# A change to a kernel

A Trainium2 kernel in Tile. Each change is traced through the code before it is run; then its result is given, and at the end why.

## The inputs

From the reference program:

~~~python
D_MODEL = 2048
BATCH = 1
SEQ = 512
DEPTH = 1
GRID_W = 64
CTX_LEN = 256
EPS = 1e-6
ATT_HEADS = 16
ATT_KV_HEADS = 4
HEAD_DIM = 64
D_ATT = ATT_HEADS * HEAD_DIM
D_KV = ATT_KV_HEADS * HEAD_DIM
WINDOW = 128
BLOCK = 128
ROPE_THETA = 10000.0
SSD_HEADS = 16
SSD_HEAD_DIM = 64
D_SSD = SSD_HEADS * SSD_HEAD_DIM
SSD_GROUPS = 4
SSD_HPG = SSD_HEADS // SSD_GROUPS
D_STATE = 128
D_XBC = D_SSD + 2 * SSD_GROUPS * D_STATE
CONV_W = 3
CHUNK = 128
D_MIX = D_ATT + D_SSD
N_IN = 2 * D_ATT + 2 * D_KV + D_SSD + D_XBC + 2 * SSD_HEADS
SPLIT_IDX = (D_ATT, D_ATT + D_KV, D_ATT + 2 * D_KV, 2 * D_ATT + 2 * D_KV, 2 * D_ATT + 2 * D_KV + D_SSD, 2 * D_ATT + 2 * D_KV + D_SSD + D_XBC, 2 * D_ATT + 2 * D_KV + D_SSD + D_XBC + SSD_HEADS)
_first_inputs = first_inputs
_narrow_inputs = first_inputs
CHUNK_2 = 64
NORM_EPS = 1e-6
A_HEADS = 12
A_HEAD_DIM = 64
A_WIDTH = A_HEADS * A_HEAD_DIM
DECAY_LORA = 96
ICLR_LORA = 96
VRES_LORA = 64
GATE_LORA = 256
A_GN_EPS = 64e-5
LRU_C = 8.0
def setup_inputs(seed=0):
    out = dict(first_inputs(seed))
    for name, value in second_inputs(seed + 1).items():
        if name != "x":
            out[name + "_2"] = value
    return out
def setup_inputs(seed=0):
    import zlib
    import numpy as np
    out = dict(_drawn_inputs(seed))
    spreads = {}
    factors = {'d_skip': 8.0}
    for name, (base, spread) in spreads.items():
        noise = np.random.default_rng([zlib.crc32(name.encode()), seed]).standard_normal(out[name].shape)
        drawn = base * np.exp(spread * noise) if base else spread * noise
        out[name] = jnp.asarray(drawn.astype(out[name].dtype))
    for name, factor in factors.items():
        out[name] = (out[name] * factor).astype(out[name].dtype)
    return out
~~~

## The kernel

This version passes the check below. Parts that the changes do not touch are left out, as marked.

~~~python
from contextlib import ExitStack
import numpy as np
import concourse.bass as bass
import concourse.tile as tile
from concourse import mybir
F32 = mybir.dt.float32
F32R = mybir.dt.float32r
BF16 = mybir.dt.bfloat16
AF = mybir.ActivationFunctionType
ALU = mybir.AluOpType
AX = mybir.AxisListType
PSUM = bass.MemoryType.PSUM
DRAM = bass.MemoryType.DRAM
D = 2048
NX = 512
NCTX = 256
KT = 16
TMP = 6
LX, LM, LA = 6, 5, 100
def shape_tables():
    f = np.float32
    p = np.arange(128)
# ... lines 23 to 39 left out
        at = (pos // 64 if d % 64 < 32 else pos % 64).astype(f)
# ... lines 41 to 62 left out
    t["invf"] = np.tile(inv, 4)[:, None].astype(f)
    lg = np.log1p(-np.exp2(-5.0 - np.arange(6, dtype=f))).astype(f)
    same = (p[:, None] // 64 == p[None, :] // 64)
# ... lines 66 to 81 left out
TABLES = shape_tables()
class Kernel:
    def __init__(self, tc, a, out):
        self.tc = tc
        self.nc = tc.nc
        self.a = a
        self.out = out
        self.n = 0
        self.fs = None
    def pool(self, name, bufs, **k):
        return self.tc.tile_pool(name=name, bufs=bufs, reuse_waits="tile", **k)
    def t(self, pool, shape, dt, tag):
        self.n += 1
        x = pool.tile(shape, dt, name=f"{tag}_{self.n}", tag=tag)
        return x
    def mm(self, out, l, r, start=True, stop=True, more=False):
        self.nc.tensor.matmul(out, lhsT=l, rhs=r, start=start, stop=stop, skip_group_check=more)
    def tr(self, out, x):
        n = x.shape[0]
        self.nc.tensor.transpose(out, x, self.ident[0:n, 0:n])
    def act(self, out, x, func, **k):
        self.nc.scalar.activation(out, x, func, **k)
    def tt(self, out, x, y, op, e=None):
        (e or self.nc.vector).tensor_tensor(out=out, in0=x, in1=y, op=op)
    def ts(self, out, x, s1, op0, s2=None, op1=None, e=None):
        e = e or self.nc.vector
        if s2 is None:
            e.tensor_scalar(out=out, in0=x, scalar1=s1, scalar2=None, op0=op0)
        else:
            e.tensor_scalar(out=out, in0=x, scalar1=s1, scalar2=s2, op0=op0, op1=op1)
    def stt(self, out, x, s, y, op0, op1):
        self.nc.vector.scalar_tensor_tensor(out=out, in0=x, scalar=s, in1=y, op0=op0, op1=op1)
    def split(self, h, l, x):
        self.nc.scalar.copy(h, x)
        self.tt(l, x, h.bitcast(F32), ALU.subtract)
# ... lines 117 to 153 left out
    def four(self, dt):
        return self.t(self.op, [128, 4, 512], dt, "op")
    def acc(self):
        return self.t(self.pa, [128, 512], F32, "acc")
    def psm(self):
        return self.t(self.pm, [128, 512], F32, "acc" if self.pm is self.pa else "psm")
    def columns(self, pool, specs, tag):
        nc = self.nc
        at = {}
# ... lines 163 to 188 left out
        return out, at
    def rsq(self, out, s, n, eps):
        self.ts(out, s, 1.0 / n, ALU.mult, eps, ALU.add)
        self.tt(out, out, self.mhalf[0:out.shape[0], 0:1].to_broadcast(list(out.shape)), ALU.pow, self.nc.gpsimd)
    def spread(self, ps, s, n):
        for i in range(n):
            self.mm(ps[:, i * 128:(i + 1) * 128], s[:, i:i + 1].to_broadcast([128, 128]), self.ident)
# ... lines 196 to 198 left out
            def pool(name, bufs, **k):
                return es.enter_context(self.pool(name, bufs, **k))
# ... lines 201 to 214 left out
    def constants(self):
        nc, c = self.nc, self.cst
        self.ones = self.t(c, [128, 128], F32, "ones")
        nc.vector.memset(self.ones, 1.0)
        self.mhalf = self.t(c, [128, 1], F32, "mhalf")
        nc.vector.memset(self.mhalf, -0.5)
    def table(self, pool, name):
        x = self.t(pool, list(TABLES[name].shape), F32, name)
        self.nc.scalar.dma_start(out=x, in_=self.a["table_" + name])
        return x
# ... lines 225 to 235 left out
        xs = [self.four(F32) for _ in range(3)]
        cs = [self.four(F32).rearrange("p j (s t) -> p (j s) t", s=2)]
# ... lines 238 to 301 left out
            def shifts(fg):
                return self.mod(wm, lead2, [fg * 512, D + fg * 512], wmp, 2, nc.sync)
# ... lines 304 to 430 left out
    def conv3(self, P, u, n, f):
        q = self.q1
        w = [self.p1[:, q[s] + f:q[s] + f + 1] for s in ("conv_w0", "conv_w1", "conv_w2", "conv_b")]
        u = u[:, 0:n]
        self.ts(u, P[:, 0:n], w[0], ALU.mult, w[3], ALU.add)
        self.stt(u, P[:, 1:n + 1], w[1], u, ALU.mult, ALU.add)
        self.stt(u, P[:, 2:n + 2], w[2], u, ALU.mult, ALU.add)
        self.act(P[:, 0:n], u, AF.Tanh)
        self.stt(u, P[:, 0:n], 1.0, u, ALU.add, ALU.mult)
    def padded(self, pool, px, pc):
        nc = self.nc
        P = self.t(pool, [128, 772], F32, "P")
        nc.vector.memset(P[:, 0:1], 0.0)
        nc.vector.memset(P[:, 513:514], 0.0)
        nc.vector.memset(P[:, 770:771], 0.0)
        nc.scalar.copy(P[:, 1:513], px)
        if pc is not None:
            nc.vector.tensor_copy(P[:, 514:770], pc)
        return P
    def ssd_group(self, g, ready, pp, p1, p2, dtT, ath, atl, ex, wd, dsk):
# ... lines 451 to 461 left out
        XB = self.t(p1, [128, 6, 384], F32, "XB")
# ... lines 463 to 491 left out
        def h4(v):
            return v.rearrange("p (h e) -> p h e", h=4)
        def added(t, dirs):
            XW = self.t(p1, [128, 2, 256], F32, "XW")
            for d in dirs:
                self.tt(h4(XW[:, d, :]), h4(XB[:, t, 0:256]),
                        wd[:, t, d * 16 + g * 4:d * 16 + g * 4 + 4].unsqueeze(2).to_broadcast([128, 4, 64]), ALU.mult)
            ps = self.psm()
            lo, hi = dirs[0] * 256, dirs[-1] * 256 + 256
            self.mm(ps[:, lo:hi], XB[:, t, 256:384], XW.rearrange("p d e -> p (d e)")[:, lo:hi])
            return ps
        def total(t, d):
            o = 64 + d * 16 + g * 4
            return ex[:, t, o:o + 4].unsqueeze(2).to_broadcast([128, 4, 64])
        S = [self.t(p1, [128, 2, 256], F32, f"S{c}") for c in range(4)]
# ... lines 507 to 522 left out
        XW = self.t(p1, [128, 2, 256], F32, "XW")
        self.tt(h4(XW[:, 0, :]), h4(S[1][:, 1, :]), total(1, 1), ALU.mult)
        self.tt(S[0][:, 1, :], S[0][:, 1, :], XW[:, 0, :], ALU.add)
        for c in range(4):
            tk = slice(c * 128, c * 128 + 128)
            seg = self.psm()
            for i, (mask, far, o) in enumerate(((self.le, self.gtr, 0), (self.ge, self.ltr, 16))):
                for v in (ath, atl):
                    A = self.t(self.p4, [128, 4, 128], F32R, "A")
# ... lines 532 to 534 left out
            W = self.t(p1, [128, 4, 128], F32, "W")
# ... lines 536 to 543 left out
            E = self.t(p2, [128, 4, 128], F32, "E")
# ... lines 545 to 564 left out
    def silu2(self, out, x):
        self.act(out, x, AF.Tanh, scale=0.5)
        self.stt(out, out, 1.0, x, ALU.add, ALU.mult)
# ... lines 568 to 610 left out
    def heads(self):
# ... lines 612 to 617 left out
        for f0, n in thirds:
# ... lines 619 to 623 left out
        p1 = self.att_pool.__enter__()
# ... lines 625 to 631 left out
        for f0, n in thirds:
# ... lines 633 to 643 left out
        for f0, n in thirds:
            ps = [self.acc() for _ in range(n)]
            self.block(w_in, [(1536 + f0 * 128, n * 128)], KT, [(ps[j], "f", j * 128, opx, True, True) for j in range(n)])
            for j in range(n):
                f = f0 + j
                s = self.t(pg, [128, NX], F32, "sl")
                self.silu2(s, ps[j])
                o = self.oT[:, f, :]
                self.stt(o, s, 0.5, o, ALU.mult, ALU.mult)
                self.squares(self.sqa, o, f == 0, s)
    def squares(self, acc, x, first, s):
        if first:
            self.act(acc, x, AF.Square)
        else:
            self.act(s, x, AF.Square)
            self.tt(acc, acc, s, ALU.add)
    def token_rsq(self, pool, acc, n, eps, tag):
        ps = self.psm()
        for i in range(4):
            self.mm(ps[:, i:i + 1], acc[:, i * 128:(i + 1) * 128], self.ones[:, 0:1])
        r = self.t(pool, [128, 4], F32, tag)
        self.rsq(r, ps[:, 0:4], n, eps)
        return r
    def token_row(self, pool, r, tag):
        ps = self.psm()
        self.spread(ps, r, 4)
        R = self.t(pool, [128, NX], F32, tag)
        self.nc.vector.tensor_copy(R, ps)
        return R
    def rope(self, pool, out, x, cos, sin):
        ps = self.psm()
        self.mm(ps, self.rot, x)
        t = self.t(pool, [128, NX], F32, "ropet")
        self.tt(t, ps, sin, ALU.mult)
        self.tt(out, x, cos, ALU.mult)
        self.tt(out, out, t, ALU.add)
    def attend(self, qr, p0, p2, p3):
# ... lines 681 to 687 left out
        for m in (self.gt, self.lt):
            b = self.t(p0, [128, 128], BF16, f"far{len(far)}")
            self.ts(b, m, -1e30, ALU.mult)
            far.append(b)
        kr = [None, None]
        def prepare(kvh):
            kp, e = kvh // 2, kvh % 2
            V = self.t(p0, [128, 6, 64], F32, f"V{e}")
# ... lines 696 to 700 left out
            KH = self.t(p0, [128, NX + NCTX], F32R, f"KH{e}")
            KL = self.t(p0, [128, NX + NCTX], F32R, f"KL{e}")
# ... lines 703 to 707 left out
            QS = self.four(F32R)
# ... lines 709 to 719 left out
        for kvh in range(4):
            for qb in range(4):
                self.attend_block(kvh, qb, *ready[kvh], sink, identb, far, p0, p2, p3)
            if kvh < 2:
                ready.append(prepare(kvh + 2))
    def attend_block(self, kvh, qb, K, QS, V, sink, identb, far, p0, p2, p3):
        nc = self.nc
        KH, KL = K
        tk = slice(qb * 128, qb * 128 + 128)
        lo, hi = max(qb - 1, 0), min(qb + 1, 3)
        xs = list(range(lo, hi + 1))
        two = len(xs) == 3
        mx = self.t(p2, [128, 4], F32, "mx")
        sums = self.t(p2, [128, 2, 4], F32, "sums")
        def masked(ps, b):
            if b == qb:
                return
            self.mm(ps, identb, far[0] if b < qb else far[1], False, False)
        if two:
# ... lines 739 to 745 left out
            PX = self.t(p2, [128, 512], F32, "PX")
            nc.scalar.copy(PX, last)
            m2 = self.t(p2, [128, 4], F32, "m2")
            nc.vector.tensor_reduce(out=m2, in_=PX.rearrange("p (h k) -> p h k", h=4), axis=AX.X, op=ALU.max)
            self.tt(m2, m2, sink[:, kvh * 4:kvh * 4 + 4], ALU.max)
        else:
            m2 = sink[:, kvh * 4:kvh * 4 + 4]
        c = slice(256 + lo * 128, 512 + lo * 128)
        P = []
        for h in range(4):
# ... lines 756 to 759 left out
            self.mm(s[:, 256:512], qh, KH[:, c], False, False)
            for i, b in enumerate(xs[0:2]):
                masked(s[:, 256 + i * 128:384 + i * 128], b)
            self.mm(s[:, 256:512], qh, KL[:, c], False, True)
            m = mx[:, h:h + 1]
            nc.vector.tensor_reduce(out=m, in_=s, axis=AX.X, op=ALU.max)
            self.ts(m, m, m2[:, h:h + 1], ALU.max, -1.0, ALU.mult)
            p = self.t(p3, [128, 512], F32, "P")
            self.act(p, s, AF.Exp, bias=m, accum_out=sums[:, 0, h:h + 1])
            P.append(p)
            if two:
                p = PX[:, h * 128:h * 128 + 128]
                self.act(p, p, AF.Exp, bias=m, accum_out=sums[:, 1, h:h + 1])
        es = self.t(p2, [128, 4], F32, "es")
        self.tt(es, sink[:, kvh * 4:kvh * 4 + 4], mx, ALU.add)
# ... lines 775 to 784 left out
        for n in range(2 + len(xs)):
# ... lines 786 to 790 left out
            PT = self.t(p2, [128, 4, 128], F32, "PT")
            nc.scalar.copy(PT.rearrange("p h q -> p (h q)"), ps)
            for e in range(2):
                self.mm(o[e * 64:e * 64 + 64, 0:256], V[:, vb, :],
                        PT.rearrange("p (j e) q -> p e j q", e=2)[:, e], n == 0, n == len(xs) + 1)
        nc.scalar.copy(self.oT[:, kvh * 2:kvh * 2 + 2, tk], o[:, 0:256].rearrange("p (j q) -> p j q", j=2))
    def merge(self):
# ... lines 798 to 800 left out
        with self.pool("mg1", 1) as p1, self.pool("mg2", 2) as p2:
            for half, acc, g in ((1, self.sqs, "ssd_g"), (0, self.sqa, "att_g")):
                r = self.token_rsq(p1, acc, 1024, 1e-6, "r")
                R = self.token_row(p1, r, f"R{half}")
                for f in range(8):
                    if f % 4 == 0:
                        h4, l4 = self.four(F32R), self.four(F32R)
                    if half:
                        y = self.t(p2, [128, NX], F32, "ym")
                        nc.sync.dma_start(out=y, in_=self.ysd[f])
# ... lines 811 to 815 left out
                    self.split(h, l, y)
                    ops[half * 8 + f] = (h, l)
        self.gate_pool.__exit__(None, None, None)
        self.att_pool.__exit__(None, None, None)
        self.xg = self.t(self.dr, [KT, 128, NX], F32, "xgd")
        self.q1f = self.q1["fin_g"]
        self.z2 = []
        w = a["w_out"][0]
        self.scale_pool = self.pool("scales", 1, side="right")
        self.scales = self.scale_pool.__enter__()
        with self.pool("wo1", 1) as p1, self.pool("wo2", 2) as p2:
            s1 = self.t(p1, [128, NX], F32, "s1")
            s2 = self.t(p1, [128, NX], F32, "s2")
            for b in range(4):
# ... lines 830 to 835 left out
                for j in range(4):
# ... lines 837 to 839 left out
                    c = self.q1f + f
                    s = self.t(p2, [128, NX], F32, "sq")
                    self.squares(s1, x1, f == 0, s)
                    self.ts(x1, x1, self.p1[:, c:c + 1], ALU.mult)
                    self.squares(s2, x1, f == 0, s)
                    c = self.q1["norm1_g"] + f
                    self.ts(z[:, j, :], x1, self.p1[:, c:c + 1], ALU.mult)
                    self.split(h4[:, j, :], l4[:, j, :], z[:, j, :])
                    self.z2.append((h4[:, j, :], l4[:, j, :]))
                nc.sync.dma_start(out=self.xg[b * 4:b * 4 + 4].rearrange("k p t -> p k t"), in_=xr)
            c = self.scales
            r1 = self.token_rsq(c, s1, D, 1e-6, "r1")
            q = self.t(c, [128, 4], F32, "rq")
            self.tt(q, r1, r1, ALU.mult)
# ... lines 854 to 857 left out
            self.r12 = self.t(c, [128, 4], F32, "r12")
            self.rsq(self.r12, q, D, 1e-6)
            self.tt(self.r12, self.r12, r1, ALU.mult)
            self.r1 = r1
            self.R12 = self.token_row(c, self.r12, "R12")
    def mod(self, wm, pool, cols, raws, step, e):
        nc = self.nc
        ps = self.acc()
        for k in range(0, KT, step):
            raw = []
            for c0 in cols:
                w = self.t(raws, [128, step, 512], F32, "wm")
                self.mod_load = e.dma_start(out=w, in_=wm[k * 128:(k + step) * 128, c0:c0 + 512].rearrange("(k p) c -> p k c", p=128))
                raw.append(w)
            for kk in range(step):
                n = k + kk
                for i, w in enumerate(raw):
                    g = 32 * (i + 2 * (n % 2))
                    self.mm(ps[g:g + 32, :], self.cs[:, n, :], w[:, kk, :], start=(n < 2), stop=(n >= KT - 2))
        row = self.t(pool, [128, 2, 256], F32, "XW").rearrange("p a b -> p (a b)")
        nc.scalar.copy(row, ps)
# ... lines 879 to 884 left out
    def project2(self, strips, rows):
        n = len(rows)
        ps = [self.acc() for _ in range(n)]
        jobs, o = [], 0
        for j, (i, m) in enumerate(rows):
            jobs.append((ps[j][0:m], "f", o, self.z2, True, True))
            o += m
        self.block(self.a["w_in_2"][0], strips, KT, jobs)
        for j, (i, m) in enumerate(rows):
            t = self.t(self.st, [128, NX], F32, "st")
            self.tt(t[0:m], ps[j][0:m], self.R12[0:m], ALU.mult)
            self.nc.sync.dma_start(out=self.pr[i][0:m], in_=t[0:m])
    def block2(self):
# ... lines 898 to 901 left out
        LORA, R, K, V, XB, QC, KC = 0, 4, 10, 16, 22, 26, 29
        self.psum_pools(3, 1, 2, 2)
        with self.pool("st", 3) as self.st, self.pool("b2", 1) as self.b2:
            b2 = self.b2
            for name in ("blk", "half", "causal", "rot2", "invf", "kdecay", "cdecay"):
                setattr(self, name, self.table(b2, name))
            self.ident2 = self.t(b2, [128, 64], F32, "ident2")
            self.tt(self.ident2, self.ident[:, 0:64], self.ident[:, 64:128], ALU.add)
            mu = a["tshift_mu_2"][0]
            with self.pool("row", 1) as self.rowp:
                self.p2, self.q2 = self.columns(b2, [
                    ("mu", mu[0:2304], 128), ("mu_w", mu[2304:2400], 96), ("mu_a", mu[2400:2496], 96), ("mu_g", mu[2496:2752], 128),
# ... lines 914 to 933 left out
            self.ts(nl, self.p2[:, q:q + 4], -1.0, ALU.mult)
            with self.pool("spl", 1) as spl:
                self.softplus(spl, self.lam8, nl)
            self.ts(self.lam8, self.lam8, -8.0, ALU.mult)
            def pair(p):
                self.project2([(p * 128, 128), (768 + p * 128, 128), (1536 + p * 128, 128)],
                              [(R + p, 128), (K + p, 128), (V + p, 128)])
            def rows(c0, n, i):
                self.project2([(c0, n * 128)], [(i + j, 128) for j in range(n)])
            with self.pool("rw1", 1) as w1, self.pool("rw2", 2) as w2, self.pool("rwt", TMP) as wt:
                def scan(p):
                    self.pm = self.prp
                    P = self.rwkv_prep(p, w1, w2, wt, R, K, V)
                    self.pm = self.prs
                    self.rwkv_inverse(p, P, w1, w2)
                    self.rwkv_scan(p, P, w1, w2)
                    self.pm = self.pmx
# ... lines 951 to 961 left out
                scan(2)
                with self.pool("lru", 1) as lru:
                    self.lru(lru, XB)
                self.project2([(4032, 128), (4160, 256)], [(QC + 2, 128), (KC, 128), (KC + 1, 128)])
                pair(3)
                scan(3)
                self.values(lambda: self.project2([(4416, 128)], [(KC + 2, 128)]))
                with self.pool("ang", 1) as ang:
                    cos, sin = self.angles(ang, ang)
                    self.turned(ang, QC, KC, cos, sin)
                pair(4)
                scan(4)
                with self.pool("ret", 1) as ret:
                    self.retention(ret, QC, KC, [0, 1, 2])
                pair(5)
# ... lines 977 to 992 left out
    def psum_pools(self, na, nm, nx=0, ns=0):
        if self.psums:
            self.psums.close()
        self.psums = ExitStack()
        e = self.psums.enter_context
        self.pa = e(self.pool("pa", na, space=PSUM))
        self.pm = self.prp = e(self.pool("pm", nm, space=PSUM))
        if nx:
            self.pmx = e(self.pool("px", nx, space=PSUM))
        if ns:
            self.prs = e(self.pool("ps", ns, space=PSUM))
# ... lines 1004 to 1018 left out
    def shifted(self, wt, out, i, m, mu):
        nc = self.nc
        P = self.t(wt, [128, 520], F32, "tmp")
        nc.vector.memset(P[0:m, 0:1], 0.0)
        nc.sync.dma_start(out=P[0:m, 1:513], in_=self.pr[i][0:m])
        nc.scalar.mul(out, P[0:m, 1:513], self.mu1[0:m, mu:mu + 1])
        self.stt(out, P[0:m, 0:NX], self.p2[0:m, mu:mu + 1], out, ALU.mult, ALU.add)
    def sigmoid(self, out, x, bias=None):
        if bias is None:
            self.act(out, x, AF.Tanh, scale=0.5)
        else:
            self.act(out, x, AF.Tanh, scale=0.5, bias=bias)
        self.ts(out, out, 0.5, ALU.mult, 0.5, ALU.add)
    def rwkv_lora(self, wt, L):
# ... lines 1033 to 1035 left out
        for j in range(4):
# ... lines 1037 to 1044 left out
            if j < 2:
                self.lo.append(x)
            else:
                nc.sync.dma_start(out=self.gd[j - 2], in_=x)
    def tmp(self, wt):
        return self.t(wt, [128, 520], F32, "tmp")[:, 0:NX]
    def reload(self, wt, src):
        x = self.t(wt, [128, NX], F32, "rel")
        self.nc.sync.dma_start(out=x, in_=src)
        return x
    def rwkv_inverse(self, p, P, w1, w2):
        nc = self.nc
        M = P["M"].rearrange("p c h t -> p (c h) t")
# ... lines 1058 to 1062 left out
        A = big[64:128, 0:256].rearrange("p (i j) -> p i j", i=16)
        T = big[64:128, 256:512].rearrange("p (i j) -> p i j", i=16)
# ... lines 1065 to 1080 left out
        TQ = big[0:64, 1024:1536].rearrange("p (u t) -> p u t", u=16)
        X = big[0:64, 1536:2048].rearrange("p (u t) -> p u t", u=16)
# ... lines 1083 to 1108 left out
    def rwkv_prep(self, p, w1, w2, wt, R, K, V):
        nc, q, a = self.nc, self.q2, self.a
        def col(name, j=p):
            return self.p2[:, q[name] + j:q[name] + j + 1]
# ... lines 1113 to 1117 left out
        self.mm(ps, lw[0:96, 0, :], x)
        cs = self.tmp(wt)
        self.act(cs, ps, AF.Tanh, scale=0.5, bias=col("w0"))
        c1 = -0.5 * float(np.exp(-0.5))
        self.ts(cs, cs, c1, ALU.mult, c1, ALU.add)
        cum = self.tmp(wt)
        for c in range(8):
            o = slice(c * 64, c * 64 + 64)
            nc.vector.tensor_tensor_scan(out=cum[:, o], data0=self.ones[:, 0:64], data1=cs[:, o], initial=0.0, op0=ALU.mult, op1=ALU.add)
        EC = self.t(wt, [128, 520], F32, "tmp").rearrange("p (c t) -> p c t", c=8)
        nc.vector.memset(EC[:, :, 0:1], 1.0)
# ... lines 1129 to 1131 left out
        PL = self.t(w2, [128, 8], F32, "PL")
# ... lines 1133 to 1141 left out
        self.ts(kk, k, col("k_k"), ALU.mult)
        sq = self.tmp(wt)
        self.act(sq, kk, AF.Square)
        ps = self.psm()
        for j in range(4):
            self.mm(ps[:, 2 * j:2 * j + 2], sq[:, j * 128:j * 128 + 128], self.half)
        rn = self.t(w2, [128, 8], F32, "rn")
        self.ts(rn, ps[:, 0:8], 1e-24, ALU.max)
# ... lines 1150 to 1156 left out
        BK = [self.t(w1, [128, 4, 2, 64], F32, f"BK{h}") for h in range(2)]
        KRt = self.four(F32)
        KR = KRt.rearrange("p a b -> p (a b)")[:, 0:1024].rearrange("p (c s t) -> p c s t", c=8, s=2)
        BKT = KRt.rearrange("p a b -> p (a b)")[:, 1024:2048].rearrange("p (c f) -> p c f", c=8)
        def ch(x):
            return x.rearrange("p (c t) -> p c t", c=8)
# ... lines 1163 to 1174 left out
        M = M4.rearrange("p a b -> p (a b)").rearrange("p (c h t) -> p c h t", c=8, h=2)
# ... lines 1176 to 1199 left out
        SV = self.t(w2, [128, 8, 128], F32, "SV")
# ... lines 1201 to 1206 left out
    def rwkv_scan(self, p, P, w1, w2):
# ... lines 1208 to 1217 left out
        XK = [P["big"][0:64, 1024:2048].rearrange("p (c h t) -> p c h t", c=4, h=2), self.t(w1, [64, 4, 2, 128], F32, "XK")]
        for g in range(2):
            cs = slice(4 * g, 4 * g + 4)
            for h in range(2):
                nc.scalar.copy(XK[g][:, :, h, 0:64], kt[hr[h], cs, :])
                nc.scalar.copy(XK[g][:, :, h, 64:128], xv[hr[h], cs, :])
        self.tt(KR[:, :, 0, :], self.ident2.unsqueeze(1).to_broadcast([128, 8, 64]),
                PL.unsqueeze(2).to_broadcast([128, 8, 64]), ALU.mult, nc.gpsimd)
        for g in range(2):
            cs = slice(4 * g, 4 * g + 4)
            wu = self.psm().rearrange("p (c t) -> p c t", c=4)
            for c in range(4):
                for h in range(2):
                    self.mm(wu[hr[h], c, :], Tp[:, (4 * g + c) * 2 + h, :], XK[g][:, c, h, :])
            for h in range(2):
                nc.scalar.mul(XK[g][:, :, h, 0:64], wu[hr[h], :, 0:64], -1.0)
                self.ts(SV[0:64, cs, hr[h]], wu[hr[h], :, 64:128], -1.0, ALU.mult)
            fq = self.psm().rearrange("p (c s t) -> p c s t", c=4, s=2)
            for c in range(4):
                for h in range(2):
                    W = XK[g][:, c, h, 0:64]
                    self.mm(fq[hr[h], c, 0, :], W, BKT[0:64, 4 * g + c, hr[h]])
                    self.mm(fq[hr[h], c, 1, :], W, M[0:64, 4 * g + c, h, 64:128])
            self.tt(KR[:, cs], KR[:, cs], fq, ALU.add)
        zb = self.psm().rearrange("p (c t) -> p c t", c=8)
        for c in range(7):
            for h in range(2):
                self.mm(zb[hr[h], c, :], BKT[:, c, hr[h]], SV[:, c, hr[h]])
        S = self.t(w1, [128, 7, 64], F32, "S")
# ... lines 1247 to 1277 left out
        nc.sync.dma_start(out=self.ym[p], in_=y)
    def group_norm(self, pool, x, n, d, eps, tag, sq):
        nc = self.nc
        m = self.t(pool, [128, n], F32, tag + "m")
        v = self.t(pool, [128, n], F32, tag + "v")
        sq = sq.rearrange("p (n d) -> p n d", n=n)
        nc.vector.tensor_reduce(out=m, in_=x, axis=AX.X, op=ALU.add)
        self.ts(m, m, 1.0 / d, ALU.mult)
        self.tt(x, x, m.unsqueeze(2).to_broadcast([128, n, d]), ALU.subtract)
        self.act(sq, x, AF.Square)
        nc.vector.tensor_reduce(out=v, in_=sq, axis=AX.X, op=ALU.add)
        self.rsq(v, v, d, eps)
        self.tt(x, x, v.unsqueeze(2).to_broadcast([128, n, d]), ALU.mult)
    def lru(self, p, XB):
        nc, q, a = self.nc, self.q2, self.a
        def col(name, f):
            return self.p2[:, q[name] + f:q[name] + f + 1]
        for f in range(4):
            P = self.t(p, [128, 516], F32, "P")
# ... lines 1297 to 1303 left out
            for w, b in (("lru_wa_2", "ba"), ("lru_wx_2", "bx")):
                W = self.t(p, [128, 128], F32, "W")
# ... lines 1306 to 1311 left out
                self.sigmoid(t, ps, col(b, f))
                g.append(t)
            la, i = g
            self.tt(i, i, xc, ALU.mult)
# ... lines 1316 to 1324 left out
            nc.sync.dma_start(out=self.ym[6 + f], in_=h)
    def gates(self, strips, tiles):
        nc = self.nc
        n = len(tiles)
        ps = [self.acc() for _ in range(n)]
        self.block(self.a["w_in_2"][0], strips, KT, [(ps[j], "f", j * 128, self.z2, True, True) for j in range(n)])
        for j, f in enumerate(tiles):
            y = self.t(self.st, [128, NX], F32, "st")
            nc.sync.dma_start(out=y, in_=self.ym[6 + f])
# ... lines 1334 to 1336 left out
            if f < 4:
                c = 0.7978845608028654
                self.act(s, x, AF.Square)
                self.ts(s, s, 0.044715 * c, ALU.mult, c, ALU.add)
                self.tt(s, s, x, ALU.mult)
# ... lines 1342 to 1348 left out
    def angles(self, p, keep):
# ... lines 1350 to 1361 left out
        for name, off in (("cos2", np.pi / 2), ("sin2", 0.0)):
# ... lines 1363 to 1373 left out
            self.act(r, r, AF.Sin)
            out.append(r)
        return out
    def turned(self, p, QC, KC, cos, sin):
# ... lines 1378 to 1391 left out
    def retention(self, p, QC, KC, prs):
        nc, q, a = self.nc, self.q2, self.a
        for pr in prs:
# ... lines 1395 to 1398 left out
            SE = self.t(p, [128, 128], F32, "SE")
            nc.vector.memset(SE, 0.0)
            for t in range(4):
# ... lines 1402 to 1408 left out
                QZ = self.t(p, [128, 2, 128], F32, "QZ")
                QD = self.t(p, [128, 2, 128], F32, "QD")
                for h in range(2):
                    self.ts(QZ[:, h, :], qr, self.half[:, h:h + 1], ALU.mult)
                    self.tt(QD[:, h, :].rearrange("p (c t) -> p c t", c=2), qr.rearrange("p (c t) -> p c t", c=2),
                            qd[:, h * 64:h * 64 + 64].unsqueeze(1).to_broadcast([128, 2, 64]), ALU.mult)
# ... lines 1415 to 1421 left out
                SD = self.t(p, [128, 2, 128], F32, "s")
# ... lines 1423 to 1428 left out
                SO = self.t(p, [128, 128], F32, "SO")
# ... lines 1430 to 1436 left out
                if t < 3:
                    SE = self.t(p, [128, 128], F32, "SE")
                    self.stt(SE, SO, cd, kv[:, 128:256], ALU.mult, ALU.add)
                ot = self.t(p, [128, 2, 128], F32, "ot")
                nc.scalar.copy(ot, o[:, 0:256].rearrange("p (h e) -> p h e", h=2))
                sq = self.t(p, [128, 256], F32, "s")
                self.group_norm(p, ot, 2, 128, 1e-5, "rg", sq)
                ps = self.psm()
                for h in range(2):
# ... lines 1446 to 1449 left out
                nc.sync.dma_start(out=self.ym[f:f + 2, :, tk].rearrange("h p t -> p h t"), in_=s)
    def fast_operands(self, temps, za, zb, tiles, order=(1, 7, 5, 6, 4, 3, 2)):
        ta, tb = slice(0, 256), slice(256, 512)
        x5, x6, x7 = temps(), temps(), temps()
        self.tt(x7, za[:, :, tb], zb[:, :, tb], ALU.subtract)
        self.tt(x5, za[:, :, ta], za[:, :, tb], ALU.subtract)
        self.stt(x6, zb[:, :, tb], -1.0, x5, ALU.mult, ALU.subtract)
        out = {}
        xs = {1: za[:, :, ta], 7: x7, 5: x5, 6: x6, 4: x7, 3: zb[:, :, tb], 2: zb[:, :, ta]}
        for i in order:
            x = xs[i]
            if i == 4:
                self.tt(x, zb[:, :, ta], x6, ALU.add)
            o = tiles()
            h, l = (o[:, k:k + 2, :].rearrange("p a (b t) -> p (a b) t", t=256) for k in (0, 2))
            self.split(h, l, x)
            out[i] = (h, l)
        return out
    def halves(self, raw, pools):
        pools.append(pools.pop(0))
        h = self.t(pools[0], [128, 2, 512], F32R, "wh")
        l = self.t(pools[0], [128, 2, 512], F32R, "wl")
        self.split(h, l, raw)
        return h, l
    def product(self, X, i, ps, h, l, j0, opens, last):
        at = [(j0 + kk, kk, t) for kk in range(2) for t in range(2)]
        for j, kk, t in at:
            xh, xl = (x[:, j % 4, t * 128:t * 128 + 128] for x in X[j // 4][i])
            self.mm(ps[:, t, :], xh, h[:, kk, :], opens and j == 0, False, not opens)
            self.mm(ps[:, t, :], xl, h[:, kk, :], False, False, not opens)
        for j, kk, t in at:
            xh = X[j // 4][i][0][:, j % 4, t * 128:t * 128 + 128]
            self.mm(ps[:, t, :], xh, l[:, kk, :], False, j == last, not opens)
    def fast_group(self, srcs, X, rp, cp, wps, parts):
        nc, tc = self.nc, self.tc
        W = {}
        def load(name, u):
            n, k = {"a11": (0, 0), "a12": (0, 8), "a21": (1, 0), "a22": (1, 8)}[name]
            r = self.t(rp, [128, 2, 512], F32, "fr")
            k = (k + 2 * u) * 128
            nc.sync.dma_start(out=r, in_=srcs[n][k:k + 256].rearrange("(k p) c -> p k c", p=128))
            W[name, u] = r
            return r
        def chained(to, name, u):
            self.tt(W[to, u], W[to, u], W.get((name, u)) if (name, u) in W else load(name, u), ALU.add)
            return W[to, u]
        weight = {
            1: lambda u: load("a11", u), 7: lambda u: chained("a11", "a21", u), 5: lambda u: chained("a21", "a22", u),
            6: lambda u: chained("a11", "a22", u), 4: lambda u: W["a22", u], 3: lambda u: chained("a11", "a12", u),
            2: lambda u: W["a12", u],
        }
        ps = {}
        def part(i, u, opens):
            with tc.high_priority(self.ahead):
                h, l = self.halves(weight[i](u), wps)
            self.product(X, i, ps[i], h, l, 2 * u, opens, 7)
        def bank():
            return self.t(self.pp, [128, 2, 512], F32, "pp")
        def result(tag):
            return self.t(cp, [128, 2, 512], F32, tag)
        for p in parts:
            for i in (1, 7, 5):
                if i not in ps:
                    ps[i] = bank()
                for u in p:
                    part(i, u, True)
                if p[-1] == 3 and i == 1:
                    p1 = result("p1")
                    nc.scalar.copy(p1, ps[1])
                elif p[-1] == 3 and i == 7:
                    w7 = result("w7")
                    nc.scalar.copy(w7, ps[7])
# ... lines 1522 to 1537 left out
        self.tt(un, ps[3], un, ALU.add)
        yield un, w7
        ps[2] = bank()
        for u in range(4):
            part(2, u, True)
        self.tt(p1, ps[2], p1, ALU.add)
        yield p1, c21
    def finish(self):
        tc, nc, a = self.tc, self.nc, self.a
        NC = 11
        ud = self.t(self.dr, [7, NC, 2, 128, 256], F32, "ud")
        x3d = self.t(self.dr, [4, 128, D], F32, "x3d")
        wg, wu, wd = a["ffn_w_gate_2"][0], a["ffn_w_up_2"][0], a["ffn_w_down_2"][0]
        with self.pool("ff0", 1) as f0:
            r3 = self.t(f0, [128, 4], F32, "r3")
            h3 = self.t(f0, [128, 4], F32, "h3")
            q3 = self.t(f0, [128, 4], F32, "q3")
            with self.pool("opx", 2) as opx:
                X = []
                made = [0]
                fx = iter(range(100))
                def tiles():
                    made[0] += 1
                    return self.four(F32R) if made[0] <= 12 else self.t(opx, [128, 4, 512], F32R, "opx")
                with self.pool("w21", 1) as p1, self.pool("w22", 2) as p2, self.pool("w23", 3) as p3:
                    s3 = self.t(p1, [128, NX], F32, "s3")
                    R1 = self.token_row(p1, self.r1, "R1")
                    za = None
                    for n, b in enumerate((0, 2, 1, 3)):
                        ps = [self.acc() for _ in range(4)]
                        self.block(a["w_out_2"][0], [(b * 512, 512)], KT, [(ps[j], "f", j * 128, self.ops2, True, True) for j in range(4)], 6)
                        xr = self.t(p1, [128, 4, NX], F32, "xr")
                        nc.sync.dma_start(out=xr, in_=self.xg[b * 4:b * 4 + 4].rearrange("k p t -> p k t"))
                        z = self.t(p3, [128, 4, NX], F32, "z3")
                        xs = self.t(p1, [128, 4, 512], F32, "xs")
                        for j in range(4):
                            f = b * 4 + j
                            x3 = xr[:, j, :]
                            self.tt(x3, x3, R1, ALU.mult)
                            self.tt(x3, x3, ps[j], ALU.add)
                            c = self.q1["norm2_g"] + f
                            self.ts(z[:, j, :], x3, self.p1[:, c:c + 1], ALU.mult)
                            s = self.t(p2, [128, NX], F32, "sq")
                            self.squares(s3, x3, n == 0 and j == 0, s)
                            pt = self.psm()
                            for t in range(4):
                                self.tr(pt[:, t * 128:t * 128 + 128], x3[:, t * 128:t * 128 + 128])
                            nc.scalar.copy(xs[:, :, j * 128:j * 128 + 128], pt.rearrange("p (t f) -> p t f", t=4))
                        nc.sync.dma_start(out=x3d[:, :, b * 512:b * 512 + 512].rearrange("t p f -> p t f"), in_=xs)
                        if n % 2 == 0:
                            za = z
                        else:
                            X.append(self.fast_operands(lambda: self.t(p1, [128, 4, 256], F32, f"fx{next(fx) % 3}"), za, z, tiles))
                    r = self.token_rsq(f0, s3, D, 1e-6, "r3s")
                    nc.vector.tensor_copy(r3, r)
                    self.ts(h3, r3, 0.5, ALU.mult)
                    self.tt(q3, r3, h3, ALU.mult)
                self.scale_pool.__exit__(None, None, None)
                self.raw_pool.__exit__(None, None, None)
                self.psums.close()
                self.psums = ExitStack()
                self.pp = self.psums.enter_context(self.pool("pp2", 3, space=PSUM))
                pt_ = self.psums.enter_context(self.pool("pt2", 2, space=PSUM))
                self.raw_pool = self.pool("fr", 10, side="right")
                rp = self.raw_pool.__enter__()
                with self.pool("fc", 1) as cp, self.pool("fu", 2) as up, self.pool("fv", 4) as uv, self.pool("fw", 1) as fw:
                    wps = [self.wp2, self.wp2, fw]
                    for c in range(NC):
                        cs = slice(c * 512, c * 512 + 512)
                        parts = ((0, 1), (2, 3)) if c == 0 else ((0, 1, 2, 3),)
                        for half, (g, u) in zip((1, 0), self.fast_group((wg[:, cs], wu[:, cs]), X, rp, cp, wps, parts)):
                            pt = [self.t(pt_, [128, 512], F32, "pt") for _ in range(2)]
                            for t in range(2):
                                m = half * 2 + t
                                s = self.t(up, [128, 512], F32, "s")
                                self.act(s, g[:, t, :], AF.Tanh, scale=h3[:, m:m + 1])
                                self.stt(s, s, 1.0, g[:, t, :], ALU.add, ALU.mult)
                                self.stt(s, s, q3[:, m:m + 1], u[:, t, :], ALU.mult, ALU.mult)
                                for f in range(4):
                                    o = f % 2 * 256 + t * 128
                                    self.tr(pt[f // 2][:, o:o + 128], s[:, f * 128:f * 128 + 128])
                            vs = [self.t(uv, [128, 2, 256], F32, "v") for _ in range(2)]
                            for k in range(2):
                                nc.scalar.copy(vs[k], pt[k].rearrange("p (f t) -> p f t", f=2))
                            if half:
                                b12, b22 = vs
                                continue
                            b11, b21 = vs
                            out = [(1, b11), (2, b21), (3, b22)]
                            if c < NC - 1:
                                x5, x6 = (self.t(up, [128, 512], F32, "s").rearrange("p (f t) -> p f t", f=2) for _ in range(2))
                                self.tt(x5, b11, b12, ALU.subtract)
                                self.tt(b12, b12, b22, ALU.subtract)
                                self.stt(x6, b22, -1.0, x5, ALU.mult, ALU.subtract)
                                out += [(5, x5), (7, b12), (6, x6)]
                            else:
                                out.append((5, b12))
                            for i, x in out:
                                nc.sync.dma_start(out=ud[i - 1, c].rearrange("f p t -> p f t"), in_=x)
                            if c < NC - 1:
                                self.tt(b21, b21, x6, ALU.add)
                                nc.sync.dma_start(out=ud[3, c].rearrange("f p t -> p f t"), in_=b21)
            with self.pool("ff1", 2) as p1, self.pool("ff2", 1) as p2:
                wps = [self.wp2, self.wp2, p2]
                acc = self.t(p2, [128, 4, D], F32, "facc")
                au = [self.t(p2, [128, 2, 512], F32, f"au{v}") for v in range(2)]
                def raw():
                    return self.t(rp, [128, 2, 512], F32, "fr")
                def bank():
                    return self.t(self.pp, [128, 2, 512], F32, "pp")
                order = (1, 7, 2, 5, 4, 6, 3)
                def operands(c):
                    X = {}
                    with tc.high_priority(400):
                        for i in order:
                            x = raw().rearrange("p a (b t) -> p (a b) t", t=256)
                            nc.sync.dma_start(out=x, in_=ud[i - 1, 2 * c:2 * c + 2].rearrange("g f p t -> p (g f) t"))
                            o = self.four(F32R)
                            h, l = (o[:, k:k + 2, :].rearrange("p a (b t) -> p (a b) t", t=256) for k in (0, 2))
                            self.split(h, l, x)
                            X[i] = (h, l)
                    return [X]
                def down(c, v, X):
                    n1 = slice(v * 1024, v * 1024 + 512)
                    n2 = slice(v * 1024 + 512, v * 1024 + 1024)
                    W = {}
                    ps = {}
                    def load(name, u):
                        k = ((c * 2 + u) * 4 + (2 if name[2] == "2" else 0)) * 128
                        return wd[k:k + 256, n1 if name[1] == "1" else n2].rearrange("(k p) c -> p k c", p=128)
                    def plain(name, u):
                        W[name, u] = raw()
                        nc.sync.dma_start(out=W[name, u], in_=load(name, u))
                        return W[name, u]
                    def plus(name, u):
                        nc.gpsimd.dma_start(out=W["a11", u], in_=load(name, u), accum_op=ALU.add)
                        return W["a11", u]
                    def both(u):
                        x, y = plain("a21", u), plain("a22", u)
                        self.tt(x, x, y, ALU.add)
                        return x
                    weight = {
                        1: lambda u: plain("a11", u), 7: lambda u: plus("a21", u), 2: lambda u: plain("a12", u),
                        5: both, 4: lambda u: W["a22", u], 6: lambda u: plus("a22", u), 3: lambda u: plus("a12", u),
                    }
                    A11, A12, A21, A22, U = acc[:, 0:2, n1], acc[:, 2:4, n1], acc[:, 0:2, n2], acc[:, 2:4, n2], au[v]
                    onto = {2: 1, 4: 7, 3: 5}
                    to = {1: U, 7: A22, 2: A11, 5: A22, 4: A21, 6: U, 3: A12}
                    for i in order:
                        ps[i] = ps[onto[i]] if i in onto else bank()
                        for u in range(2):
                            with tc.high_priority(self.ahead):
                                h, l = self.halves(weight[i](u), wps)
                            self.product(X, i, ps[i], h, l, 2 * u, i not in onto, 3)
                        if c == 0 and i not in (5, 6):
                            nc.scalar.copy(to[i], ps[i])
                        else:
# ... lines 1695 to 1703 left out
                X = operands(0)
                for c in range(NC // 2):
                    down(c, 0, X)
                    down(c, 1, X)
                    if c + 1 < NC // 2:
                        X = operands(c + 1)
                c = NC - 1
                with tc.high_priority(400):
# ... lines 1712 to 1716 left out
                    W = []
                    for b in range(4):
                        h4, l4 = self.four(F32R), self.four(F32R)
                        for k in range(0, 4, 2):
                            r = raw()
                            nc.sync.dma_start(out=r, in_=wd[c * 512 + k * 128:c * 512 + k * 128 + 256, b * 512:b * 512 + 512].rearrange("(k p) c -> p k c", p=128))
                            self.split(h4[:, k:k + 2, :], l4[:, k:k + 2, :], r)
                        W.append((h4, l4))
                    fg = []
                    for i in range(2):
                        fg.append(raw())
                        nc.sync.dma_start(out=fg[i].rearrange("p a b -> p (a b)"),
                                          in_=a["final_norm_g_2"][i * 1024:i * 1024 + 1024].rearrange("(o d) -> o d", o=1).to_broadcast([128, 1024]))
                for t in range(4):
                    s4 = self.t(p1, [128, 4], F32, "s4")
                    tk = slice(t * 128, t * 128 + 128)
                    for b in range(4):
                        if b % 2 == 0:
                            two = bank()
                        ps = two[:, b % 2, :]
                        for k in range(4):
                            self.mm(ps, uh[:, k, tk], W[b][0][:, k, :], k == 0, False)
                            self.mm(ps, uh[:, k, tk], W[b][1][:, k, :], False, False)
                            self.mm(ps, ul[:, k, tk], W[b][0][:, k, :], False, k == 3)
                        v = acc[:, t, b * 512:b * 512 + 512]
                        self.tt(v, v, ps, ALU.add)
                        self.act(au[b // 2][:, b % 2, :], v, AF.Square, accum_out=s4[:, b:b + 1])
                    r4 = self.t(p1, [128, 1], F32, "r4")
                    nc.vector.tensor_reduce(out=r4, in_=s4, axis=AX.X, op=ALU.add)
                    self.rsq(r4, r4, D, 1e-6)
                    for b in range(4):
                        o = slice(b * 512, b * 512 + 512)
                        self.stt(acc[:, t, o], acc[:, t, o], r4, fg[b // 2][:, b % 2, :], ALU.mult, ALU.mult)
                        nc.sync.dma_start(out=self.out[0, tk, o], in_=acc[:, t, o])
_OUTS = [((1, 512, 2048), "float32")]
def build(nc, inputs):
    arrays = {}
    aps = {}
    given = dict(inputs)
    given.update({"table_" + k: v for k, v in TABLES.items()})
    for name, v in given.items():
        v = np.ascontiguousarray(v)
        if v.size == 0:
            continue
        arrays[f"in_{name}_dram"] = v
        aps[name] = nc.dram_tensor(f"in_{name}_dram", v.shape, mybir.dt.from_np(v.dtype), kind="ExternalInput").ap()
    outs = []
    for i, (shape, dtype) in enumerate(_OUTS):
        outs.append(nc.dram_tensor(f"out_{i}_dram", shape, mybir.dt.from_np(np.dtype(dtype)), kind="ExternalOutput").ap())
    with tile.TileContext(nc, schedule_with_timeline_sim=True) as tc:
        Kernel(tc, aps, outs[0]).run()
    return arrays
def kernel(**inputs):
    import concourse.bacc as bacc
    from concourse.bass_utils import run_bass_kernel_spmd
    nc = bacc.Bacc("TRN2", target_bir_lowering=False, num_devices=1)
    arrays = build(nc, inputs)
    r = run_bass_kernel_spmd(nc, [arrays], core_ids=[0])
    return r.results[0]["out_0_dram"]
~~~

## The check

Each version is built for the chip and then run in the instruction-level simulator with its race detector on. The run must end, and the outputs must be finite and agree with the reference within bounds. A version can fail by a data race, a semaphore race, a deadlock, NaN or inf, wrong values, a read of memory that it has not written, or a refusal by the build. The simulator fills memory that was never written with NaN and refuses most reads of bytes that still belong to an earlier tile. Tile gives a tile its slot at its first write; tiles of one tag take their slots in the order in which the code first writes them, while other ready work may be reordered; a deadlock over slots is found when the kernel is built.

## Change 1, to the kernel above

~~~diff
--- before.py
+++ after.py
@@ -1480,12 +1480,17 @@
         for j, kk, t in at:
             xh = X[j // 4][i][0][:, j % 4, t * 128:t * 128 + 128]
             self.mm(ps[:, t, :], xh, l[:, kk, :], False, j == last, not opens)
+    def ring(self, pools):
+        def raw():
+            pools.append(pools.pop(0))
+            return self.t(pools[-1], [128, 2, 512], F32, "raw")
+        return raw
     def fast_group(self, srcs, X, rp, cp, wps, parts):
         nc, tc = self.nc, self.tc
         W = {}
         def load(name, u):
             n, k = {"a11": (0, 0), "a12": (0, 8), "a21": (1, 0), "a22": (1, 8)}[name]
-            r = self.t(rp, [128, 2, 512], F32, "fr")
+            r = rp()
             k = (k + 2 * u) * 128
             nc.sync.dma_start(out=r, in_=srcs[n][k:k + 256].rearrange("(k p) c -> p k c", p=128))
             W[name, u] = r
@@ -1560,7 +1565,7 @@
                     made[0] += 1
                     return self.four(F32R) if made[0] <= 12 else self.t(opx, [128, 4, 512], F32R, "opx")
                 with self.pool("w21", 1) as p1, self.pool("w22", 2) as p2, self.pool("w23", 3) as p3:
-                    s3 = self.t(p1, [128, NX], F32, "s3")
+                    s4 = self.t(p1, [128, 4, 4], F32, "s4")
                     R1 = self.token_row(p1, self.r1, "R1")
                     za = None
                     for n, b in enumerate((0, 2, 1, 3)):
@@ -1577,35 +1582,34 @@
                             self.tt(x3, x3, ps[j], ALU.add)
                             c = self.q1["norm2_g"] + f
                             self.ts(z[:, j, :], x3, self.p1[:, c:c + 1], ALU.mult)
-                            s = self.t(p2, [128, NX], F32, "sq")
-                            self.squares(s3, x3, n == 0 and j == 0, s)
                             pt = self.psm()
                             for t in range(4):
                                 self.tr(pt[:, t * 128:t * 128 + 128], x3[:, t * 128:t * 128 + 128])
                             nc.scalar.copy(xs[:, :, j * 128:j * 128 + 128], pt.rearrange("p (t f) -> p t f", t=4))
                         nc.sync.dma_start(out=x3d[:, :, b * 512:b * 512 + 512].rearrange("t p f -> p t f"), in_=xs)
+                        for t in range(4):
+                            self.act(self.t(p2, [128, 512], F32, "sq"), xs[:, t, :], AF.Square, accum_out=s4[:, t, n:n + 1])
                         if n % 2 == 0:
                             za = z
                         else:
                             X.append(self.fast_operands(lambda: self.t(p1, [128, 4, 256], F32, f"fx{next(fx) % 3}"), za, z, tiles))
-                    r = self.token_rsq(f0, s3, D, 1e-6, "r3s")
-                    nc.vector.tensor_copy(r3, r)
+                    nc.vector.tensor_reduce(out=r3, in_=s4, axis=AX.X, op=ALU.add)
+                    self.rsq(r3, r3, D, 1e-6)
                     self.ts(h3, r3, 0.5, ALU.mult)
                     self.tt(q3, r3, h3, ALU.mult)
                 self.scale_pool.__exit__(None, None, None)
-                self.raw_pool.__exit__(None, None, None)
                 self.psums.close()
                 self.psums = ExitStack()
                 self.pp = self.psums.enter_context(self.pool("pp2", 3, space=PSUM))
                 pt_ = self.psums.enter_context(self.pool("pt2", 2, space=PSUM))
-                self.raw_pool = self.pool("fr", 10, side="right")
-                rp = self.raw_pool.__enter__()
+                fr = self.pool("fr", 7, side="right")
+                raw = self.ring([self.wp] * 3 + [fr.__enter__()] * 7)
                 with self.pool("fc", 1) as cp, self.pool("fu", 2) as up, self.pool("fv", 4) as uv, self.pool("fw", 1) as fw:
                     wps = [self.wp2, self.wp2, fw]
                     for c in range(NC):
                         cs = slice(c * 512, c * 512 + 512)
                         parts = ((0, 1), (2, 3)) if c == 0 else ((0, 1, 2, 3),)
-                        for half, (g, u) in zip((1, 0), self.fast_group((wg[:, cs], wu[:, cs]), X, rp, cp, wps, parts)):
+                        for half, (g, u) in zip((1, 0), self.fast_group((wg[:, cs], wu[:, cs]), X, raw, cp, wps, parts)):
                             pt = [self.t(pt_, [128, 512], F32, "pt") for _ in range(2)]
                             for t in range(2):
                                 m = half * 2 + t
@@ -1641,8 +1645,6 @@
                 wps = [self.wp2, self.wp2, p2]
                 acc = self.t(p2, [128, 4, D], F32, "facc")
                 au = [self.t(p2, [128, 2, 512], F32, f"au{v}") for v in range(2)]
-                def raw():
-                    return self.t(rp, [128, 2, 512], F32, "fr")
                 def bank():
                     return self.t(self.pp, [128, 2, 512], F32, "pp")
                 order = (1, 7, 2, 5, 4, 6, 3)
@@ -1748,6 +1750,7 @@
                         o = slice(b * 512, b * 512 + 512)
                         self.stt(acc[:, t, o], acc[:, t, o], r4, fg[b // 2][:, b % 2, :], ALU.mult, ALU.mult)
                         nc.sync.dma_start(out=self.out[0, tk, o], in_=acc[:, t, o])
+            fr.__exit__(None, None, None)
 _OUTS = [((1, 512, 2048), "float32")]
 def build(nc, inputs):
     arrays = {}
~~~

### Trace

1. The hunks in order.
   - `ring(pools)` is new. It rotates a list and returns `self.t(pools[-1], [128, 2, 512], F32, "raw")`, a 4 KiB per partition tile.
   - `fast_group.load` takes `rp()` instead of a tile of tag "fr".
   - `s3` [128,512] becomes `s4` [128,4,4] in `w21`.
   - The `squares` call on `x3` goes. After the `x3d` DMA, four Square activations on `xs[:, t, :]` write `s4[:, t, n:n+1]`.
   - `token_rsq` and the copy go. `tensor_reduce` of `s4` into `r3`, then `rsq` in place, replace them.
   - `self.raw_pool.__exit__` goes. "fr" has 7 buffers in place of 10, and the ring is `[self.wp] * 3 + [fr] * 7`.
   - `fast_group` gets `raw`, and the old `raw()` of the down phase goes.
   - `fr.__exit__` is added at the end of `ff0`.

2. Sum of squares: is the index right? `pt` block t holds the transpose of `x3[:, t*128...]`, with tokens on partitions. `xs[:, t, j*128...]` collects features, so `xs[:, t, :]` is 128 tokens by 512 features of block b. For n = 0, 1 and 3 the accumulator lands in `s4[:, t, 0]`, `s4[:, t, 1]` and `s4[:, t, 3]`. All 16 columns are written before the reduce. The reduce over X folds n, leaving `r3[:, t]`. The old `token_rsq` put token block i in column i as well, so `h3[:, m:m+1]` reads the same tokens. This closes on `accum_out=s4[:, t, n:n + 1]`.

3. Do those operands suit their engines? `xs` and "sq" are SBUF F32, and "sq" keeps shape [128,512]. `rsq(r3, r3, ...)` runs a VectorE scale-and-add, then GpSimd pow on SBUF. `mhalf` is written in `constants`. `xs` of the next block has one buffer and must wait for the DMA and the four activations, which are readers of the tile that Tile tracks. No cycle arises: the activations need only `xs`, `s4` and a "sq" slot. The removed copy of `r` carried only the move out of "r3s", and `r3` is now written directly.

4. Pool order on the right side. `scale_pool` is still exited first, then "fr" is opened above whatever stays. `fr.__exit__` sits at the indentation of the `ff1` block, after it. `self.raw_pool` now keeps its earlier object. Where it was opened and where `self.wp` is set lie in left-out lines. The sizes agree with the passing code if `self.wp` has three "raw" slots: 3 + 7 = 10 slots of 4 KiB, as before.

5. Names. In the down phase, `raw()` now resolves to the ring closure made before the "fc" block, in the same function. `rp` has no other printed use in `finish`. This closes on `raw = self.ring(...)`.

6. The ring order. `pools.append(pools.pop(0))`, then `pools[-1]`: call 0 gives `wp`, calls 1 and 2 give `wp`, calls 3 to 9 give `fr`, and call 10 gives `wp` again. The choice is fixed by call number, whichever pool has a free slot.

7. The calls for c = 0, with `parts = ((0, 1), (2, 3))` and the printed loop `for i in (1, 7, 5)`:
   - part (0,1): a11u0 = 0 (wp), a11u1 = 1 (wp), a21u0 = 2 (wp), a21u1 = 3, a22u0 = 4, a22u1 = 5 (fr);
   - part (2,3): a11u2 = 6, a11u3 = 7, a21u2 = 8, a21u3 = 9 (fr), a22u2 = 10 (wp), a22u3 = 11 (wp);
   - product 3: a12u0 = 12 (wp), a12u1..3 = 13..15 (fr).

8. Who holds the `wp` slots at call 10? The a11u0 and a11u1 tiles are still needed by weight 6 (`chained("a11", "a22", u)`) and weight 3 (`chained("a11", "a12", u)`). The a21u0 tile has its last reader in product 5, u = 0, so its slot is free. Call 10 (a22u2) takes that slot.

9. Call 11, a22u3: can it get a `wp` slot? The three holders are now a11u0, a11u1 and a22u2. The a22u2 tile is read by weight 5 at u = 2, weight 6 at u = 2 and weight 4 (`W["a22", u]`). Its release therefore comes only after product 4. The a11 tiles are released only after the split for product 3.

10. Could those later readers run first and free a slot? Weight 5 at u = 3 needs a22u3. Its `wh`/`wl` tiles are the 12th pair, and the following pairs rotate over `wps = [self.wp2, self.wp2, fw]`. With the seven-product order given in `fast_operands`, 6 is next: pairs 13 to 16, of which pair 16 (6, u = 3) also needs a22u3. Pair 19 is 4, u = 2. Tiles of one tag are first written in code order. Pair 12 blocks one of the two pools and pair 16 the other, since by rotation positions 12 and 16 differ by one place mod 3. If both fell in `wp2`, pair 19 shares the place of 16 and is behind it anyway. So pair 19 cannot be written before a22u3 arrives. The a11 release is also blocked: a12u0 is call 12, tag "raw" in `wp`, behind call 11. Hence a22u3 waits on a slot whose release waits on a22u3.

11. Is this at odds with the passing ten-slot version? At call 10 there the live tiles are a11u0..3, a21u2..3 and a22u0..1, eight in all, with two of ten slots free. Call 11 makes at most ten. A strict rotation would have demanded the slot of a11u0 at call 10 and stuck there, so the old pool serves any free slot. The split removes just that: `fr` has free slots (a21u1's among them) that call 11 may not use.

12. Can products 6, 4 and 3 run inside the first part, in the left-out lines? PSUM pool "pp2" has 3 slots, all held by `ps[1]`, `ps[7]` and `ps[5]` at least until `p[-1] == 3`. The printed loop visits only 1, 7 and 5. A fresh slot for 6 in part (0,1) is not available, which supports step 10.

13. Later groups, briefly. For c = 1, calls 16 to 31 put a21u0..2 in `wp`, which free during product 5, and a22 in `fr`. Nothing stands out there. The down phase is reached only after c = 0.

14. The statistics rewrite, the names and the pool exits close. The one fault is slot starvation on `wp` at the twelfth load of the first group, before any output. It depends on `self.wp` having three "raw" slots, whose line is left out but fits the 3 + 7 = 10 count. With three it holds on every schedule and would be found while building. The forecast is a deadlock over slots.

Verdict before the run: it deadlocks (chance of passing: 14 in 100).

### Result

The version deadlocked.

~~~text
DeadlockException: Deadlock detected!
Tile raw_3439_19706 (needed by I-19707, InstDMACopy from kernel.py::1495) is waiting for a slot of tag 'raw' of pool 'wp' (bufs=3); all of that tag's slots are held by raw_3402_19495, raw_3405_19513, raw_3436_19687.
Tile raw_3470_19921 (needed by I-19922, InstDMACopy from kernel.py::1495) is waiting for a slot of tag 'raw' of pool 'fr' (bufs=7); all of that tag's slots are held by raw_3416_19571, raw_3419_19590, raw_3422_19609, raw_3425_19627, raw_3432_19666, raw_3464_19883, raw_3467_19902.
Tile wh_3452_19798 (needed by I-19800, InstTensorCopy from kernel.py::115) is waiting for a slot of tag 'wh' of pool 'fw' (bufs=1); all of that tag's slots are held by wh_3445_19745.
If the tiles on a line above must be live at the same time, raise bufs= for their tag or give some of them another tag.
  line 1776, in kernel: arrays = build(nc, inputs)
  line 1769, in build: with tile.TileContext(nc, schedule_with_timeline_sim=True) as tc:
~~~

## Trying a fix

Steps 8 to 11 found it: `raw_3439` is a22u3, and 'wp' (bufs=3) is held by a11u0 (`raw_3402`), a11u1 (`raw_3405`) and a22u2 (`raw_3436`). The repair must place long-lived a11 tiles in 'fr' and give each later load its predecessor's pool.

~~~diff
--- before.py
+++ after.py
@@ -1482,7 +1482,9 @@
             self.mm(ps[:, t, :], xh, l[:, kk, :], False, j == last, not opens)
     def ring(self, pools):
-        def raw():
-            pools.append(pools.pop(0))
-            return self.t(pools[-1], [128, 2, 512], F32, "raw")
+        ends = [pools[0], pools[-1]]
+        def raw(i=None):
+            if i is None:
+                pools.append(pools.pop(0))
+            return self.t(pools[-1] if i is None else ends[i], [128, 2, 512], F32, "raw")
         return raw
     def fast_group(self, srcs, X, rp, cp, wps, parts):
@@ -1491,5 +1493,6 @@
         def load(name, u):
             n, k = {"a11": (0, 0), "a12": (0, 8), "a21": (1, 0), "a22": (1, 8)}[name]
-            r = rp()
+            short = (name, u) in (("a21", 0), ("a21", 1), ("a21", 2), ("a22", 2), ("a22", 3), ("a12", 0))
+            r = rp(0 if short else 1)
             k = (k + 2 * u) * 128
             nc.sync.dma_start(out=r, in_=srcs[n][k:k + 256].rearrange("(k p) c -> p k c", p=128))
~~~

In 'wp', a22u2, a22u3 and a12u0 follow a21u0 to a21u2, which product 5 releases. In 'fr', a12u1 follows a21u3, and a12u2 and a12u3 follow a22u0 and a22u1, released after product 4. The next group repeats this. In the down phase eight ring loads take at most three 'wp' and seven 'fr' slots. The total stays ten. Left-out lines and a fault hidden behind the deadlock remain the risk. Chance of passing: 85 in 100.

The patched version passed the check.

The run confirms that choosing the pool by load name ends the deadlock for the check; the patched version was not run on a chip. The patch cures the fault and keeps the ring for the down phase, but gives up call-number rotation in `fast_group`. "must place long-lived a11 tiles in 'fr'" is too strong: one ten-slot pool served before. Releasing a22 before product 3 rested on left-out lines. The count of "eight ring loads" covers one `down` call; `operands` makes seven more ring calls, so only the run shows that the down phase does not lock.

## Why change 1 failed

A tile waits for a slot of its own pool's tag, whatever another pool has free; the message shows this by naming one pool on each line. The ring bound each load to a pool by its call number alone. Before the change one pool "fr" with ten slots served every load, so any freed slot would do and the live tiles never needed more than ten.

On a chip. The build stops while the instructions are being ordered, so no program exists and nothing reaches a chip.

The trace in hindsight. Steps 6 to 9 decided it; their holders and waiting tile match the message exactly.

Step 10, "Pair 12 blocks one of the two pools and pair 16 the other", is false: pairs 12 and 16 both fall in `wp2`; `fw` is stopped by pair 14, wh_3445. Its reason from a12u0 covers a11u0 only: a12u1 has a slot in `fr` (raw_3464), and a11u1 stays held because its last split, pair 22, queues behind pair 12 in `wp2`.

Step 13, "Nothing stands out there", is false. For c = 1, `fr` gets a11u0..3 (calls 16 to 19), a21u3 (23), a22u0 and a22u1 (24, 25): seven of seven. Call 26 (a22u2) then waits for a21u3, which product 5 at u = 3 releases only once call 27 (a22u3), behind it in `fr`, has its slot. Step 14's "The one fault" falls with it. No run showed that second deadlock; in the patched version a22u2 and a22u3 go to `wp`, so it does not arise.

The message settles step 4's assumption of three `wp` slots. The product order in step 10 rested on left-out lines. The statistics rewrite stands in the patched version.

To carry over. When one slot pool is split and each load is bound to one part, list the live tiles per pool at each load, in the first group and a steady one. Check that each load's own pool has a free slot, or can free one without a reader that depends on that load or on a load behind it in the same pool.
